# Retiming the layer-1 norm and joint-FFN hand-over: squares shared between two engines, an interleaved down-projection, and ordering edges for weight preparation

A Trainium2 kernel in Tile, reviewed for correctness before it was run.

## The reference

~~~python
import jax, jax.numpy as jnp
from jax import lax
import numpy as np
D_MODEL = 1024
BATCH = 1
SEQ = 1024
DEPTH = 2
N_MIXERS = 2
CONV_WIDTH = 31
POOL_WINDOWS = (2, 4, 8, 16)
N_POOL_GROUPS = len(POOL_WINDOWS)
POOL_GROUP_DIM = D_MODEL // N_POOL_GROUPS
D_FF = ((8 * D_MODEL // 3 + 255) // 256) * 256
N_ADA = 6
EPS = 1e-6
N_CONV_LAYERS = (DEPTH + 1) // 2
N_POOL_LAYERS = DEPTH // 2
kernel_name = "hybrid_conformer_conv_multiscale_pool_trunk"
def rms_norm(x, g):
    xf = x.astype(jnp.float32)
    y = xf * lax.rsqrt(jnp.mean(xf * xf, axis=-1, keepdims=True) + EPS)
    return (y * g.astype(jnp.float32)).astype(x.dtype)
def layer_norm(x, g, b):
    xf = x.astype(jnp.float32)
    mu = jnp.mean(xf, axis=-1, keepdims=True)
    var = jnp.mean(jnp.square(xf - mu), axis=-1, keepdims=True)
    y = (xf - mu) * lax.rsqrt(var + EPS)
    return (y * g.astype(jnp.float32) + b.astype(jnp.float32)).astype(x.dtype)
def modulate(h, shift, scale):
    return h * (1.0 + scale[:, None, :]) + shift[:, None, :]
def conformer_conv(h, w1, b1, w_dw, b_dw, ln_g, ln_b, w2, b2):
    u = h @ w1 + b1
    a, g = jnp.split(u, 2, axis=-1)
    u = a * jax.nn.sigmoid(g)
    u = lax.conv_general_dilated(
        u, w_dw[:, None, :].astype(u.dtype),
        window_strides=(1,), padding=[(CONV_WIDTH - 1, 0)],
        dimension_numbers=("NWC", "WIO", "NWC"),
        feature_group_count=D_MODEL) + b_dw
    u = jax.nn.silu(layer_norm(u, ln_g, ln_b))
    return u @ w2 + b2
def multiscale_pool(h, w_grp, ls):
    B, S, D = h.shape
    hf = h.astype(jnp.float32).reshape(B, S, N_POOL_GROUPS, POOL_GROUP_DIM)
    cs = jnp.cumsum(hf, axis=1)
    cs = jnp.concatenate([jnp.zeros_like(cs[:, :1]), cs], axis=1)
    t = jnp.arange(S)
    pooled = []
    for gi, w in enumerate(POOL_WINDOWS):
        lo = jnp.maximum(t + 1 - w, 0)
        win_sum = cs[:, t + 1, gi] - cs[:, lo, gi]
        cnt = (t + 1 - lo).astype(jnp.float32)
        pooled.append(win_sum / cnt[None, :, None])
    pooled = jnp.stack(pooled, axis=2)
    mixed = (pooled - hf).astype(h.dtype)
    y = jnp.einsum("bsgc,gcd->bsgd", mixed, w_grp).reshape(B, S, D)
    return y * ls
def swiglu_ffn(h, w_gate, w_up, w_down):
    return (jax.nn.silu(h @ w_gate) * (h @ w_up)) @ w_down
def setup_inputs(seed: int = 0) -> dict:
    key = jax.random.key(seed)
    ks = iter(jax.random.split(key, 32))
    D, F = D_MODEL, D_FF
    nrm = lambda shape, s: jax.random.normal(next(ks), shape, jnp.float32) * s
    return {
        "x": nrm((BATCH, SEQ, D), 1.0),
        "c": nrm((BATCH, D), 1.0),
        "ada_w": nrm((DEPTH, D, N_ADA * D), 0.5 * D ** -0.5),
        "ada_b": nrm((DEPTH, N_ADA * D), 0.01),
        "norm_mix_g": 1.0 + nrm((DEPTH, D), 0.02),
        "norm_ffn_g": 1.0 + nrm((DEPTH, D), 0.02),
        "conv_w1": nrm((N_CONV_LAYERS, D, 2 * D), D ** -0.5),
        "conv_b1": nrm((N_CONV_LAYERS, 2 * D), 0.01),
        "conv_wdw": nrm((N_CONV_LAYERS, CONV_WIDTH, D), CONV_WIDTH ** -0.5),
        "conv_bdw": nrm((N_CONV_LAYERS, D), 0.01),
        "conv_ln_g": 1.0 + nrm((N_CONV_LAYERS, D), 0.02),
        "conv_ln_b": nrm((N_CONV_LAYERS, D), 0.01),
        "conv_w2": nrm((N_CONV_LAYERS, D, D), D ** -0.5),
        "conv_b2": nrm((N_CONV_LAYERS, D), 0.01),
        "pool_w": nrm((N_POOL_LAYERS, N_POOL_GROUPS, POOL_GROUP_DIM, POOL_GROUP_DIM), POOL_GROUP_DIM ** -0.5),
        "pool_ls": 1.0 + nrm((N_POOL_LAYERS, D), 0.02),
        "ffn_w_gate": nrm((DEPTH, D, F), D ** -0.5),
        "ffn_w_up": nrm((DEPTH, D, F), D ** -0.5),
        "ffn_w_down": nrm((DEPTH, F, D), F ** -0.5),
        "final_g": 1.0 + nrm((D,), 0.02),
    }
def reference(x, c, ada_w, ada_b, norm_mix_g, norm_ffn_g,
              conv_w1, conv_b1, conv_wdw, conv_bdw, conv_ln_g, conv_ln_b,
              conv_w2, conv_b2, pool_w, pool_ls,
              ffn_w_gate, ffn_w_up, ffn_w_down, final_g):
    c_act = jax.nn.silu(c)
    for i in range(DEPTH):
        mod = c_act @ ada_w[i] + ada_b[i]
        sh_m, sc_m, g_m, sh_f, sc_f, g_f = jnp.split(mod, N_ADA, axis=-1)
        h = modulate(rms_norm(x, norm_mix_g[i]), sh_m, sc_m)
        j = i // N_MIXERS
        if i % N_MIXERS == 0:
            y = conformer_conv(h, conv_w1[j], conv_b1[j], conv_wdw[j], conv_bdw[j],
                               conv_ln_g[j], conv_ln_b[j], conv_w2[j], conv_b2[j])
        else:
            y = multiscale_pool(h, pool_w[j], pool_ls[j])
        x = x + (1.0 + g_m)[:, None, :] * y
        h = modulate(rms_norm(x, norm_ffn_g[i]), sh_f, sc_f)
        y = swiglu_ffn(h, ffn_w_gate[i], ffn_w_up[i], ffn_w_down[i])
        x = x + (1.0 + g_f)[:, None, :] * y
    return rms_norm(x, final_g)
_drawn_inputs = setup_inputs
def setup_inputs(seed=0):
    import zlib
    import numpy as np
    out = dict(_drawn_inputs(seed))
    spreads = {}
    factors = {'ada_b': 2.817,
     'norm_mix_g': 3.078,
     'norm_ffn_g': 2.879,
     'conv_b1': 8.0,
     'conv_bdw': 5.308,
     'conv_ln_g': 3.871,
     'conv_ln_b': 8.0,
     'conv_b2': 5.964,
     'pool_ls': 4.758,
     'final_g': 2.836}
    for name, (base, spread) in spreads.items():
        noise = np.random.default_rng([zlib.crc32(name.encode()), seed]).standard_normal(out[name].shape)
        drawn = base * np.exp(spread * noise) if base else spread * noise
        out[name] = __import__('jax').numpy.asarray(drawn.astype(out[name].dtype))
    for name, factor in factors.items():
        out[name] = (out[name] * factor).astype(out[name].dtype)
    return out
~~~

## The kernel before

This version passed the check below.

Parts that the change does not touch are left out, as marked.

~~~python
import math
from contextlib import ExitStack, contextmanager
import concourse.bass as bass
import concourse.tile as tile
from concourse import mybir
from concourse.masks import make_identity
from concourse._compat import with_exitstack
F32 = mybir.dt.float32
F32R = mybir.dt.float32r
I32 = mybir.dt.int32
AF = mybir.ActivationFunctionType
ALU = mybir.AluOpType
MUL, ADD, SUB = ALU.mult, ALU.add, ALU.subtract
P = 128
D = 1024
S = 1024
KT = D // P
F = 2816
NF = F // P
DEPTH = 2
CW = 31
HALO = CW - 1
WINDOWS = (2, 4, 8, 16)
PHALO = max(WINDOWS) - 1
ALIGN = 32
EPS = 1e-6
CHUNKS = ((0, 512), (512, 512))
CENTRED = (0, 2, 3, 1, 5, 6, 4, 7)
ENDS = ((0, 256), (256, 256))
GROUP = 2
W_BUFS = 9
RAW_BUFS = 4
ADA_BUFS = 2
BANKS = 6
FIRST = 4
SHARED = (5, 6)
PHASED = (7,)
PH = 4
SHIFTS = 8
PHTAPS = 29
PHLEN = 135
OUT_B = 3
LOAD = {"load": 9.0, "late": 5.0, "second": 11.0, "settle": 8.0, "mean": 7.0, "slow": 18.0, "next": 4.0}
AHEAD = 4
SLOWER = 0.08
STRETCH = 1.35
LATER = 300
WARM = (22, 10, 6)
COVER, EARLY_K, COVER_K = (0, 0, 2), 1, (4, 7)
FREE = 4
EARLY_X = 4
WARM_LAST = 5
PREPARED = 120
PLAIN, UNTIL = 4, 18
WHOLE = 6
T2_AT, T3_AT = ((0, 1), (0, 1), (0, 1), (1, 0)), ((1, 0), (0, 1), (1, 0), (1, 0))
TURNED = ((27,), (22, 23, 24, 25, 26, 27, 29))
SLOTS = (4, 6, 8, 10, 12, 13, 15, 17, 18, 20, 22, 24, 26, 28)
ORDER = ("w11", "w12", "s2", "s1", "s3", "s4", "w22")
MADE_AHEAD = 3
OUT_AT = 5
DELAY = {"stats": 2.75, "spread": 1.5}
DELAY_FIRST = {"stats": 2.75, "spread": 2.6}
DELAY_AMONG = {"stats": 2.75, "spread": 4.2}
DELAY_BEHIND = {"stats": 8, "spread": 4}
DELAY_WHOLE = {"stats": -2.0, "spread": 1.0}
DELAY_MIXED = {"stats": 3.4, "spread": 1.5}
MX_AT = (0, 1, 0, 1, 1, 0, 1, 0)
_COLS = {}
_n = 0
# ... lines 71 to 77 left out
NVEC = _n
NTAPS = CW * KT
class Chunk:
    def __init__(self, i):
        self.i = i
        self.t0, self.n = CHUNKS[i]
        self.width = HALO + self.n
        self.made = 0
PRICES = {
# ... lines 87 to 90 left out
class Engine:
    def __init__(self, eng, key, clock, prices, order):
        self.eng, self.key, self.clock, self.prices, self.order = eng, key, clock, prices, order
        self.spent = 0.0
# ... lines 95 to 108 left out
def trunk(ctx, tc, xT, c, vec, ada, adan, w1, w2, wgu, wdn, wdp, wdq, wpl, wph, out):
# ... lines 110 to 112 left out
    V_ = Engine(nc.vector, "V", clock, PRICES["V"], lambda i: order(i))
    G_ = Engine(nc.gpsimd, "G", clock, PRICES["G"], lambda i: order(i))
    S_ = Engine(nc.scalar, "S", clock, PRICES["S"], lambda i: order(i))
# ... lines 116 to 124 left out
    def order(ins):
        if behind[0] and last_mm[0] is not None:
            tc.add_manual_dep(ins.ins, last_mm[0], edge, reason="behind the products")
# ... lines 128 to 133 left out
    def load_next(dst, src):
        d = nc.sync.dma_start(dst, src)
        if last_load[0] is not None:
            tc.add_manual_dep(d.ins, last_load[0], edge, reason="loads in order")
# ... lines 138 to 142 left out
    cst = ctx.enter_context(tc.tile_pool(name="cst", bufs=1))
    firsts = ctx.enter_context(tc.tile_pool(name="firsts", bufs=KT))
    slots = ctx.enter_context(tc.tile_pool(name="slots", bufs=2 * KT))
    wts = ctx.enter_context(tc.tile_pool(name="wts", bufs=W_BUFS))
    raws = ctx.enter_context(tc.tile_pool(name="raws", bufs=RAW_BUFS))
    tmp = ctx.enter_context(tc.tile_pool(name="tmp", bufs=2))
    ps = ctx.enter_context(tc.tile_pool(name="ps", bufs=BANKS, space=bass.MemoryType.PSUM))
    kept = ctx.enter_context(tc.tile_pool(name="kept", bufs=1, space=bass.MemoryType.DRAM))
# ... lines 151 to 188 left out
    class Task:
        def __init__(self, gen, urgent=False, at=None, delay=None):
            self.delay = delay
            self.gen, self.done, self.urgent, self.until, self.mark = gen, False, urgent, 0.0, None
# ... lines 193 to 214 left out
    TMPW = max(n for _, n in CHUNKS)
    def slot(ch, name, dt=F32R):
        return slots.tile([P, ch.n], dt, tag=f"s{ch.i}", name=nm(name))
    def wslot(ch, name, dt=F32, first=0, n=0):
        t = slots.tile([P, ALIGN + ch.n], dt, tag=f"u{ch.i}", name=nm(name), bufs=KT)
# ... lines 220 to 225 left out
    def bank(name):
        return ps.tile([P, 512], F32, tag="mm", name=nm(name))
    def spare_bank(name):
        return ps.tile([P, 512], F32, tag="ca", name=nm(name), bufs=2)
    alt = [0]
    def output(name, spread):
        if spread:
            alt[0] += 1
# ... lines 234 to 236 left out
    def temp(n, name="t", bufs=0):
        t = tmp.tile([P, TMPW], F32, tag=name if bufs else "t", name=nm(name), bufs=bufs or 4)
        return t[:, :n]
    def window(n, name):
        t = tmp.tile([P, PHALO + TMPW], F32, tag="win", name=nm(name), bufs=3)
        return t[:, :n]
    def wide(name, dt=F32):
        return raws.tile([P, D], dt, tag="wide", name=nm(name), bufs=1)
    cact = wide("cact")
    vecs = cst.tile([P, NVEC], F32, name="vecs")
    spent = {name: cst.tile([P, 256], F32, name=name) for name in ("taps", "halos", "ccols")}
    wdw = spent["taps"][:, :NTAPS]
    x = [None, [cst.tile([P, B.n], F32, name=f"x_1_{k}") for k in range(KT)]]
    def x_first():
        return [firsts.tile([P, A.n], F32, tag="x", name=nm("x_0")) for _ in range(KT)]
# ... lines 252 to 254 left out
    crow = raws.tile([P, D], F32, tag="raw", name="crow")[0:1]
    nc.scalar.dma_start(crow, c)
    ones = cst.tile([P, P], F32, name="ones")
    V_.memset(ones, 1.0 / D)
    S_.activation(tmp.tile([P, 16], F32, tag="col0", name="first_act", bufs=1)[:, 0:1], ones[:, 0:1], AF.Silu)
    ident = cst.tile([P, P], F32, name="ident")
# ... lines 261 to 265 left out
    quarters = cst.tile([P, 4], F32, name="quarters")
# ... lines 267 to 273 left out
    mod = cst.tile([P, DEPTH * 6 * KT], F32, name="mod")
    gains = cst.tile([P, 4, DEPTH * KT], F32, name="gains")
# ... lines 276 to 282 left out
    def ada_load(src):
        w = raws.tile([P, D], F32, tag="ada", name=nm("adaw"), bufs=ADA_BUFS)
# ... lines 285 to 320 left out
    Q = D // 4
    def ada_columns(js):
# ... lines 323 to 326 left out
        for i, (j, k) in enumerate(todo):
# ... lines 328 to 341 left out
            if k == KT - 1:
                rows = tmp.tile([P, Q], F32, tag="rows", name=nm("rows"), bufs=1)
                S_.copy(rows, acc[:, :Q])
                if hold[0] is not None:
                    tc.add_manual_dep(S_.last.ins, st["silu"], edge, reason="behind the gate")
        held_back.append((j, rows))
    held_back = []
    def columns_done(j, rows, cols):
        for h in range(2):
            matmul(cols[:, 4 * h : 4 * h + 4], rows[:, h * P : h * P + P], quarters, start=True, stop=True)
# ... lines 352 to 362 left out
    def copied(ins):
        copies.append(ins)
        if hold[0] is not None:
            tc.add_manual_dep(ins, hold[0], edge, reason="behind the squares")
    def load_weight(src, n=D, load=nc.sync.dma_start, summed=False, low=None):
        raw = raws.tile([P, D], F32, tag="raw", name=nm("raw"))[:, :n]
        as_src = lambda t: t if len(src.shape) == 2 else t.rearrange("p (a b) -> p a b", a=src.shape[1])
        load(as_src(raw), src)
        hi, lo = (wts.tile([P, D], F32R, tag="w", name=nm("w"))[:, :n] for _ in range(2))
# ... lines 372 to 386 left out
    def rsqrt(v, y, t, first=0):
# ... lines 388 to 393 left out
        for _ in range(3):
# ... lines 395 to 399 left out
            yield
    def warm(count, home=None):
        if count:
            idle = (home or spare_bank)("idle")
            for _ in range(count):
                matmul(idle[:, :P], ones, ones, start=True, stop=True)
    def mean_rsqrt(acc, n, keep=False, tag="col1", warmed=0, more=(), cover=(int, int, int), first=0):
        count = n // P
        yield "stats"
        b = bank("var")
        parts = (acc, *more)
        cover[0]()
        for j, part in enumerate(parts):
            for i in range(count):
                matmul(b[:, i : i + 1], part[:, i * P : (i + 1) * P], ones[:, 0:1], start=not more or i + j == 0,
                       stop=part is parts[-1], **({"skip_group_check": True} if more else {}))
        warm(warmed)
        cover[1]()
        v, t = b[:, :count], b[:, 16 : 16 + count]
        V_.tensor_scalar(v, v, EPS, None, op0=ADD)
        col = tmp.tile([P, 16], F32, tag=tag, name=nm("col"), bufs=1)[:, :count]
        yield from rsqrt(v, col, t, first)
        yield "spread"
        r = spare_bank("rstd") if "taps_done" in st else bank("rstd")
        for i in range(count):
            matmul(r[:, i * P : (i + 1) * P], col[:, i : i + 1].broadcast_to([P, P]), ident, start=True, stop=True)
# ... lines 426 to 430 left out
        held = temp(n, "ny", 2)
        with tc.high_priority(offset=first):
            S_.copy(held, r)
        return held
    class Squares:
        def __init__(self, ch, psum=False):
            self.ch, self.acc, self.psum = ch, None, psum
        def add(self, k):
            ch = self.ch
            if self.acc is None:
                self.acc = bank("acc") if self.psum else temp(ch.n, "acc", 2)
                S_.activation(self.acc, x[ch.i][k], AF.Square)
            else:
                sq = temp(ch.n)
                S_.activation(sq, x[ch.i][k], AF.Square)
                was = self.acc
                if self.psum and k == KT - 1:
                    self.acc = temp(ch.n, "acc", 2)
                V_.tensor_tensor(self.acc, was, sq, op=ADD)
    def sum_sq(srcs, n, into=None, first=0):
        acc = None
        for s in srcs:
            if acc is None:
                acc = temp(n, "acc", 2) if into is None else into[:, :n]
                S_.activation(acc, s, AF.Square)
            else:
                sq = temp(n)
                with tc.high_priority(offset=first):
                    S_.activation(sq, s, AF.Square)
                V_.tensor_tensor(acc, acc, sq, op=ADD)
            yield
        return acc
    def xsub(ch, k, o, n):
        return x[ch.i][k][:, o : o + n]
    def rms(ch, keep=False):
        acc = yield from sum_sq(x[ch.i], ch.n)
        return (yield from mean_rsqrt(acc, ch.n, keep))
    def now(gen):
        while True:
# ... lines 470 to 473 left out
    def modulated(ch, l, ffn, h, rstd, k, lows=None):
# ... lines 475 to 479 left out
        if lows and k > 1:
            tc.add_manual_dep(V_.last.ins, lows[k - 2], edge, reason="in the products' order")
# ... lines 482 to 503 left out
    class Own:
        def __init__(self, src):
            self.src = src
    def own(unit_):
        return unit_[0], tuple(Own(w) for w in unit_[1])
    def run_units(cap, early):
        queue = [w for ws, _ in units for w in ws]
        loaded = list(early)
# ... lines 512 to 545 left out
    def conv_glu(ch, p, ba, bg, behind_=None):
# ... lines 547 to 549 left out
        if behind_ is not None:
            tc.add_manual_dep(S_.last.ins, behind_, edge, reason="behind the norm")
        V_.scalar_tensor_tensor(u[:, HALO:], ba, V("conv_b1", p), sg, op0=ADD, op1=MUL)
        if "tap" in st:
            tc.add_manual_dep(V_.last.ins, st["tap"], edge, reason="behind the taps given out so far")
        if ch.i == 0:
            G_.tensor_copy(uhalo[:, p, :], u[:, ch.n : ch.n + HALO])
    def conv_in(*todo, later=False):
# ... lines 558 to 584 left out
        unit(emit, *[w1[p, i] for p in tiles for i in range(2)])
    def conv_split(ch, p, early):
        def emit(take):
            conv_u(ch, p)
# ... lines 589 to 603 left out
    class Taps:
        def __init__(self, ch, p):
            self.ch, self.p, self.done, self.urgent = ch, p, False, False
            self.next, self.acc, self.part, self.busy = 0, None, None, 0
            tasks.append(self)
        def step(self, e):
# ... lines 610 to 615 left out
            if self.next < CW - 1:
# ... lines 617 to 637 left out
                elif self.part is None:
                    self.part = window(n, "pa")
                    G_.tensor_scalar(self.part, u[:, j : j + n], w(j), 0.0, op0=MUL, op1=ADD)
                    if st.get("behind norm"):
                        tc.add_manual_dep(G_.last.ins, st.pop("behind norm"), synced, reason="behind the norm")
# ... lines 643 to 661 left out
    class Phased:
        def __init__(self, i):
            self.i, self.p = i, PHASED[i]
        def load(self):
# ... lines 666 to 717 left out
    def silu_in_order(vs, rstd, hv, n):
        last = [None]
        def chained():
            if last[0] is not None:
                tc.add_manual_dep(V_.last.ins, last[0], edge, reason="as the products take them")
# ... lines 723 to 746 left out
    def layer_norm_silu(ch):
# ... lines 748 to 766 left out
        S_.activation(tmp.tile([P, 16], F32, tag="col0", name=nm("col"), bufs=1)[:, 0:1], acc[:, 0:1], AF.Silu)
# ... lines 768 to 781 left out
    def conv_out(ch, squares, behind=None):
# ... lines 783 to 788 left out
        def emit_of(ds):
            def emit(take):
# ... lines 791 to 800 left out
                if behind is not None and ds[-1] == KT - 1:
                    hold[0] = S_.last.ins.name
                    for ins in copies:
                        tc.add_manual_dep(ins, hold[0], edge, reason="behind the squares")
# ... lines 805 to 852 left out
    def pool_out(ch, l, pair, squares):
# ... lines 854 to 865 left out
        return emit, (wpl[pair] if ch.i else Own(wpl[pair]),)
    def update(ch, d, b, gate, l):
        xs = x[ch.i][d]
        V_.scalar_tensor_tensor(xs, b, gate[:, l * KT + d : l * KT + d + 1], xs, op0=MUL, op1=ADD)
    def ffn_p1(ch, l, f, pick, soon=False, home=None, first=0, every=4):
        def emit(take):
            h = st["h", ch.i]
# ... lines 873 to 882 left out
    def gated(ch, f, outs, soon=False, held=None, home=None):
# ... lines 884 to 888 left out
        else:
            g = raws.tile([P, D], F32R, tag="ada", name=nm("gpair"), bufs=ADA_BUFS)
# ... lines 891 to 895 left out
        for ins in held or ():
            tc.add_manual_dep(ins, st["silu"], edge, reason="behind the gate")
# ... lines 898 to 900 left out
    def ffn_first(ch, l, between):
        def emit(take):
# ... lines 903 to 915 left out
            wt = take()
            outs.append(output("up", False))
            for k in range(KT):
                products(outs[3], wt, k, h[k], k == 0, k == KT - 1)
# ... lines 920 to 925 left out
    def ffn_p2(ch, l, fs, pick):
        def emit(take):
# ... lines 928 to 930 left out
            for d0 in range(0, KT, step_):
                ds = range(d0, d0 + step_)
                bs = [output("dn", pick) for _ in ds]
                for i, (g, wt) in enumerate(zip(gs, wd)):
                    for d, b in zip(ds, bs):
                        products(b, wt, d, g, i == 0, i == len(gs) - 1)
                for d, b in zip(ds, bs):
                    update(ch, d, b, gate_f, l)
                pace()
        return emit, tuple(wdn[l, f] for f in fs)
    def ffn_four(ch, l, dp):
        def emit(take):
            wt = take()
            gs = [st["g", ch.i, f] for f in range(4)]
            for d in (2 * dp, 2 * dp + 1):
                b = output("dn", True)
                for i, g in enumerate(gs):
                    at = slice(i * 2 * P + (d % 2) * P, i * 2 * P + (d % 2 + 1) * P)
                    for j, (wp, a) in enumerate(((0, 0), (0, 1), (1, 0))):
                        matmul(b, wt[wp][:, at], g[a], start=i + j == 0, stop=i == 3 and j == 2)
                    if i == 1:
                        pace()
                update(ch, d, b, gate_f, l)
                pace()
        return emit, (wdq[dp],)
    def ffn(ch, l, pick, at_end=False, start=0, pend=None):
        us = []
        ends = [NF - n for n in range(0, NF - start, GROUP)][::-1]
        for f0, f1 in zip([start] + ends, ends):
            fs = list(range(f0, f1))
            for i, f in enumerate(fs):
                us.append(ffn_p1(ch, l, f, pick))
                if i == (len(fs) - 1 if fs[-1] == NF - 1 else 0) and pend is not None:
                    us.append(pend)
            last = at_end and fs[-1] == NF - 1
# ... lines 966 to 968 left out
    H = 256
    QUAD = D // 2
    LEFT, RIGHT = slice(0, H), slice(H, 2 * H)
    FRONT, BACK = slice(0, QUAD), slice(QUAD, D)
# ... lines 973 to 1000 left out
    class Pair:
        def __init__(self, ch, l, f, which):
            self.ch, self.l, self.f, self.which, self.made = ch, l, f, which, None
        def load(self):
            self.raws, self.srcs = [], []
            for i in range(2):
                raw = raws.tile([P, D], F32, tag="raw", name=nm("raw"))
# ... lines 1008 to 1012 left out
        def prepare(self, behind_rows=False):
# ... lines 1014 to 1017 left out
            def placed():
                if behind_rows:
                    tc.add_manual_dep(V_.last.ins, st["rows", self.ch.i], edge, reason="behind the combined rows")
# ... lines 1021 to 1025 left out
            def fresh():
                t = wts.tile([P, D], F32R, tag="w", name=nm("w"))
# ... lines 1028 to 1060 left out
    class Downs:
        def __init__(self, ch, l, fs, dps):
            self.ch, self.l, self.fs, self.dps = ch, l, fs, dps
            self.todo = [d for dp in dps for d in (2 * dp, 2 * dp + 1)]
            self.tiles, self.raw = {}, None
        def fetch(self):
            if self.raw is None:
                self.raw = raws.tile([P, D], F32, tag="raw", name=nm("raw")).rearrange("p (f d) -> p f d", f=2)
                src = wdn[self.l, self.fs[0] : self.fs[0] + 2].rearrange("f p d -> p f d")[:, :, self.dps[0] * 2 * P : (self.dps[1] + 1) * 2 * P]
                nc.sync.dma_start(self.raw, src)
        def load(self, dp):
# ... lines 1072 to 1076 left out
            wt = wts.tile([P, D], F32R, tag="w", name=nm("w")).rearrange("p (s f d) -> p s f d", s=2, f=2)
# ... lines 1078 to 1085 left out
        def slot(self, out=None):
# ... lines 1087 to 1097 left out
            pace()
    def ffn_pair(ch, l, me, following, downs, later, plain_first=False):
        def emit(take):
            wt = take()
# ... lines 1102 to 1174 left out
    def alone(downs, later=None):
        def emit(take):
            if later is not None:
                later.fetch()
            while downs.todo:
                downs.slot(lambda n: output(n, True))
                if later is not None and len(downs.todo) == 4:
                    later.load(later.dps[0])
            reserve[0] = 0
        return emit, ()
    def ffn_mixed(ch, l, plain, until, at_end=False, beside=None, beside_at=0):
        soon = plain == 2
        before = []
        for f in range(0, plain, 2):
            before += [ffn_p1(ch, l, f, True), ffn_p1(ch, l, f + 1, True, soon)]
            if f:
                before.insert(-1, own(ffn_p2(ch, l, [f - 2, f - 1], True)))
        mates = [Pair(ch, l, f, which) for f in range(plain, until, 2) for which in range(2)]
        mine, theirs = [None] * len(mates), []
        for i, f in enumerate(range(plain - 2, until - 2, 2)):
            first, second = Downs(ch, l, (f, f + 1), (0, 1)), Downs(ch, l, (f, f + 1), (2, 3))
            for at, d in ((2 * i + 1, first), (2 * i + 2, second)):
                if at < len(mates):
                    mine[at] = d
                else:
                    theirs.append(d)
        last, = theirs
        before.insert(-1, (lambda take: mine[1].fetch(), ()))
        paired = [(lambda take: mates[0].prepare(soon), ())]
        for i, me in enumerate(mates):
            if i + 1 == len(mates):
                paired.append((lambda take: reserve.__setitem__(0, 2), ()))
            paired.append(ffn_pair(ch, l, me, mates[i + 1] if i + 1 < len(mates) else None, mine[i], (mine + [last])[i + 1], soon and i == 0))
            if i == beside_at and beside is not None:
                paired.append((lambda take: T.__setitem__(beside[0], Task(beside[1]())), ()))
        paired.append((lambda take: last.load(last.dps[1]), ()))
        if at_end:
            return before, paired, [alone(last), ending(ch, l, [until - 2, until - 1])]
        rest = ffn(ch, l, True, at_end, until, ffn_p2(ch, l, [until - 2, until - 1], True))
        rest[1:1] = [alone(last)]
        rest[-3:-1] = rest[-2], rest[-3]
        for i in (4, -1):
            rest[i] = own(rest[i])
        return before, paired, rest
    class Joint(Pair):
        def __init__(self, l, f, which):
            super().__init__(B, l, f, which)
            self.parts, self.early = {}, False
        def halves(self, name, src, again=None):
            t = wts.tile([P, D], F32R, tag="w", name=nm("w"))
            hi, lo = self.parts[name] = t[:, FRONT], t[:, BACK]
            if again is not None:
                low_by_dma(src, hi, lo, again)
                return
            S_.copy(hi, src)
            V_.tensor_tensor(lo, src, f32(hi), op=SUB)
        def front(self):
            if "w11" not in self.parts:
                with tc.high_priority(offset=-PREPARED):
                    self.halves("w11", self.raws[0][:, FRONT])
                    self.halves("w12", self.raws[0][:, BACK], self.srcs[0][:, BACK] if self.early else None)
        def prepare(self):
            if self.made is not None:
# ... lines 1238 to 1241 left out
            def summed(a, b, tag="acc"):
                t = temp(QUAD, tag, 2)
                V_.tensor_tensor(t, a, b, op=ADD)
                return t
            with tc.high_priority(offset=-PREPARED):
                s1 = summed(a21, a22)
                s2 = summed(s1, a11)
# ... lines 1249 to 1251 left out
                self.halves("s4", summed(s2, a12))
                self.halves("w22", a22, self.srcs[1][:, BACK] if self.early else None)
            self.made = self.parts
    class JointDowns(Downs):
        def __init__(self, l, fs, dps, chs):
            super().__init__(None, l, fs, dps)
            self.todo = [(d, ch) for ch in chs for d in self.todo]
        def slot(self, out=None):
            d, ch = self.todo.pop(0)
            self.load(d // 2)
            wt = self.tiles[d // 2]
            b = (out or spare_bank)("dn")
            for i, f in enumerate(self.fs):
                g = st["g", ch.i, f]
                for j, (wp, a) in enumerate(((0, 0), (0, 1), (1, 0))):
                    matmul(b, wt[:, wp, i, (d % 2) * P : (d % 2 + 1) * P], g[a], start=i + j == 0, stop=i == 1 and j == 2)
            update(ch, d, b, gate_f, self.l)
            if d % 2 == 0:
                self.load(d // 2 + 1)
            pace()
    class Ring:
        def __init__(self):
            self.tiles, self.n, self.queue, self.made = None, 0, [], {}
        def make(self, count):
            if self.tiles is None:
                whole = [wts.tile([P, D], F32R, tag="w", name=nm("ring")) for _ in range(2)]
# ... lines 1278 to 1290 left out
    class Seven:
        def __init__(self, l, fs, half):
            self.l, self.fs, self.half = l, fs, half
            self.todo = [(block, j) for block in ORDER for j in range(2)]
            self.raw, self.sums, self.banks = None, None, {}
            ring.queue += [(self, block) for block in ORDER]
        def fetch(self):
# ... lines 1298 to 1300 left out
            if self.half == 0:
                raw = raws.tile([P, D], F32, tag="raw", name=nm("raw")).rearrange("p (f h d) -> p f h d", f=2, h=2)
# ... lines 1303 to 1353 left out
    def wholes():
        st["whole"] = []
        for h in st["h", 0]:
            t = slot(B, "whole", F32)
            V_.tensor_tensor(t, f32(h[0]), f32(h[1]), op=ADD)
            tc.add_manual_dep(V_.last.ins, st["low", 0], edge, reason="behind the rows")
            st["whole"].append(t)
            yield
    def joint_rows():
        half = KT // 2
        for name in ("t1", "t4"):
            st["kept", name] = [[kept.tile([P, 512], F32, name=nm(name)) for _ in range(2)] for _ in range(half)]
        st["kept", "front"] = [kept.tile([P, 512], F32, name=nm("front")) for _ in range(half)]
# ... lines 1367 to 1383 left out
        for k in range(half):
# ... lines 1385 to 1398 left out
            V_.scalar_tensor_tensor(q, a, -1.0, d, op0=MUL, op1=SUB)
            st["t2"].append(split(q, [wslot(B if k else A, n, F32R, at * ALIGN, 512) for n, at in zip(("t2hi", "t2lo"), T2_AT[k])]))
            V_.scalar_tensor_tensor(b, q, -1.0, b, op0=MUL, op1=SUB)
            yield
            st["t1"].append(split(a, [slot(B, n) for n in ("t1hi", "t1lo")]))
            keep("t1", k, st["t1"][k])
            yield
            st["t3"].append(split(e, [wslot(B if last else A, n, F32R, at * ALIGN, 512) for n, at in zip(("t3hi", "t3lo"), T3_AT[k])]))
            passing = lambda: slot(B, "t4") if k < half // 2 else tmp.tile([P, PHALO + TMPW], F32R, tag="win", name=nm("t4"), bufs=3)[:, :512]
            keep("t4", k, split(b, [passing() for _ in range(2)]))
            yield
            if last:
                second()
    def streamed(name, home):
        got = []
        for k in range(KT // 2):
            tiles = [slot(home, name) for _ in range(2)]
            for src, t in zip(st["kept", name][k], tiles):
                sync.dma_start(f32(t), src)
            got.append(tiles)
        return got
    def joint_unit(l, me, following, downs, later, first=False, last=False):
        def emit(take):
# ... lines 1422 to 1435 left out
            slots_at = () if first else SLOTS
            at = [0]
            def block(out, part, acts, start, came=None):
                for k, act in enumerate(acts):
                    cols = slice(k * P, (k + 1) * P)
                    if came is not None:
# ... lines 1442 to 1455 left out
            if up:
                sg = st["sg"]
                if "blocks" not in st:
                    g11, g21 = st["G"]
                    g22 = raws.tile([P, D], F32R, tag="raw", name=nm("gpair"))
                    st["blocks"] = {key: (g[:, FRONT], g[:, BACK]) for key, g in (("g11", g11), ("g21", g21), ("g22", g22))}
                    for key in ("t1", "t2", "t3", "t4"):
                        st["blocks"][key] = [firsts.tile([P, 512], F32R, tag="x", name=nm(key)) for _ in range(2)]
            block(a, "w11", ha[:half], True)
            S_.copy(ra, a)
            if x[0] is not None and not first:
                st["kept", "x"] = [kept.tile([P, 512], F32, name=nm("x")) for _ in range(KT)]
                for dst, t in zip(st["kept", "x"], x[0]):
                    sync.dma_start(dst, t)
                x[0] = None
# ... lines 1471 to 1481 left out
            if first:
                for each in downs:
                    while each.todo:
                        each.slot(lambda n: output(n, True))
                finish(T["rows"])
            pace()
            block(a, "s2", st["t2"], False)
            S_.copy(rb, a)
            block(right, "s1", st.pop("t1"), True)
            S_.copy(qb, right)
            t4 = streamed("t4", B)
            if following is not None:
                following.prepare()
                st["ahead"]()
            else:
                reserve[0] = 3
# ... lines 1498 to 1503 left out
            if later is not None and ring.tiles is None:
                minus = st["minus"] = tmp.tile([P, KT], F32, tag="minus", name="minus", bufs=1)
                V_.tensor_scalar(minus, gate_f[:, l * KT : (l + 1) * KT], -1.0, None, op0=MUL)
                s_ = wide("scaled")
                st["scaled"] = s_[:, :512], s_[:, 512:]
                st["pieces"] = [spent[n] for n in ("taps", "halos", "ccols")] + [tmp.tile([P, Q], F32, tag="rows", name=nm("piece"), bufs=1)]
# ... lines 1510 to 1517 left out
            if up and last:
                g12 = wts.tile([P, D], F32R, tag="w", name=nm("gpair"))
# ... lines 1520 to 1543 left out
            else:
                qa = temp(512)
                with tc.high_priority(offset=LATER):
                    V_.scalar_tensor_tensor(qa, a, -1.0, sg[3], op0=MUL, op1=MUL)
                    given("g21", qa)
            if up and last:
# ... lines 1550 to 1552 left out
                for t, src in zip(x[0], st["kept", "x"]):
                    d = nc.gpsimd.dma_start(t, src)
                    tc.add_manual_dep(d.ins, came[3], synced, reason="behind the streamed block")
            elif up:
                V_.scalar_tensor_tensor(qa, qb, -1.0, qa, op0=MUL, op1=SUB)
                given("t4", qa)
            pace()
        return emit, (me,)
    def ffn_joint(l, start):
        mates = [Joint(l, f, which) for f in range(start, NF, 2) for which in range(2)]
        whole = lambda f, chs: [JointDowns(l, (f, f + 1), dps, chs) for dps in ((0, 1), (2, 3))]
        mine = [whole(start - 2, (A,)), []]
        for f in range(start, NF - 2, 2):
            mine += [[Seven(l, (f, f + 1), half)] for half in range(2)]
        mine += [[each] for each in whole(NF - 2, (B, A))]
        mates[0].early = True
        for each in mine[0]:
            each.early = True
        def begin(take):
            mates[0].front()
            for each in mine[0]:
                for dp in each.dps:
                    each.load(dp)
        us = [(begin, ())]
        for i, me in enumerate(mates):
            later = mine[i + 1]
            us.append(joint_unit(l, me, mates[i + 1] if i + 1 < len(mates) else None, mine[i], later[0] if later else None,
                                 i == 0, i + 1 == len(mates)))
        (second,), (final,) = mine[-2:]
        return us, [alone(second, final), alone(final)]
    def ending(ch, l, fs):
        def scaled(k, o, n, rstd, eng):
            xs = xsub(ch, k, o, n)
            eng.tensor_tensor(xs, xs, rstd, op=MUL)
            (nc.scalar if k % 2 else nc.sync).dma_start(out[:, k, ch.t0 + o : ch.t0 + o + n], xs)
        def normed(o, n, parts, last):
            steps = mean_rsqrt(parts[0], n, not last, warmed=WARM_LAST if last else 0, more=parts[1:])
            for said in steps:
                if said in ("stats", "spread"):
                    yield
                if said == "spread":
                    break
            for k in range(KT):
# ... lines 1596 to 1663 left out
    for h in range(2):
        S_.activation(cact[:, h * 512 : h * 512 + 512], spread_c[h], AF.Silu, scale=float(D))
        tc.add_manual_dep(S_.last.ins, squared, edge, reason="behind the squares")
# ... lines 1667 to 1674 left out
    def ada_pair(k):
        w = [wts.tile([P, D], F32, tag="w", name=nm("adaw")) for _ in range(2)]
# ... lines 1677 to 1679 left out
    def behind_that(name, reason):
        tc.add_manual_dep(V_.last.ins, name, edge, reason=reason)
# ... lines 1682 to 1696 left out
    col = tmp.tile([P, 16], F32, tag="col1", name=nm("col"), bufs=1)[:, :count]
# ... lines 1698 to 1707 left out
    for k in range(KT + 1):
# ... lines 1709 to 1721 left out
        if k < KT:
# ... lines 1723 to 1737 left out
            else:
                first_hi = S_.last.ins.name
                raw = raws.tile([P, D], F32, tag="raw", name=nm("raw"))
                load_next(raw.rearrange("p (a b) -> p a b", a=2 * FIRST), w1k[0])
                wt = [wts.tile([P, D], F32R, tag="w", name=nm("w")) for _ in range(2)]
                S_.copy(wt[0], raw)
                S_.copy(rstd_a, r)
                tc.add_manual_dep(S_.last.ins, first_hi, edge, reason="the first tile reads the bank")
# ... lines 1746 to 1767 left out
    T = {}
# ... lines 1769 to 1853 left out
    unit(lambda take: stretch.__setitem__(0, 1.0))
    def pool_stats(ch, into=None):
        acc = yield from sum_sq(x[ch.i], ch.n, into)
        steps = st["spread", ch.i] = mean_rsqrt(acc, ch.n, True, "col2")
# ... lines 1858 to 1870 left out
    def pooled(us, ch, out_at):
# ... lines 1872 to 1874 left out
        for i, (e, ws) in enumerate(us):
            if i == out_at:
                need(("pool", ch.i))
                squares = Squares(ch)
                add(pool_out(ch, 1, q, squares) for q in range(2))
                if ch.i == 0:
                    ada_need((1, 3), (1, 4), (1, 5))
                put(("nf", ch.i), lambda: norm(ch, 1, True, ("hn", ch.i), True, squares), True, delay=DELAY_AMONG)
            unit(e, *ws)
        need(("nf", ch.i))
        unit(lambda take: st.__setitem__(("h", ch.i), st["hn", ch.i]))
    def put_eager(name, gen):
        def emit(take):
            T[name] = Task(gen(), False, 0)
            T[name].eager = True
            for _ in range(2):
                step(T[name], "V")
        unit(emit)
    def paired(ch, us):
        need(("T", ch.i))
        add(us)
    before, pairs, rest = ffn_mixed(B, 0, PLAIN, UNTIL)
    put(("T", 1), lambda: combined(B))
    add(before[:2])
    put(("stats", 0), lambda: pool_stats(A))
    add(before[2:])
    need(("stats", 0))
    paired(B, pairs)
    pooled(rest[:-1], A, OUT_AT)
    def stats_whole(ch):
        acc = yield from sum_sq(x[ch.i], ch.n, first=LATER)
        st["rstd", ch.i] = yield from mean_rsqrt(acc, ch.n, True, "col2", first=LATER)
    def given(key):
        return st.pop(key)
        yield
    def pool_whole(ch):
        while ("rstd", ch.i) not in st:
            yield "wait"
        st["spread", ch.i] = given(("rstd", ch.i))
        yield from pool(ch)
    def mixed_norm(squares):
        st["rstd", 1] = yield from mean_rsqrt(squares.acc, 512, True, first=LATER)
    squares_b = Squares(B)
    def mixer(pair):
        emit, ws = pool_out(B, 1, pair, squares_b)
        def until(take):
            forced[0] = True
# ... lines 1922 to 1925 left out
            if pair:
                T["nf", 1] = Task(mixed_norm(squares_b), True, delay=DELAY_MIXED)
                rows = T["rows"] = Task(joint_rows(), False, 0)
                rows.eager = True
        return until, ws
    home = lambda f: "pair" if f + 2 >= WHOLE else "wide" if f + 3 == WHOLE else None
    p1 = lambda f: ffn_p1(A, 1, f, True, f + 5 > WHOLE, home(f), LATER if f + 5 > WHOLE else 0, 2 if f == 1 else 4)
    def holding(u):
        def emit(take):
            u[0](take)
            reserve[0] = 2
        return emit, u[1]
    add([p1(0)])
    put_eager("wholes", wholes)
    add([rest[-1]])
    put(("stats", 1), lambda: stats_whole(B), True, delay=DELAY_WHOLE)
    put_eager(("pool", 1), lambda: pool_whole(B))
    four = [ffn_four(A, 1, dp) for dp in range(4)]
    add([p1(1), p1(2), p1(3), four[0], four[1], mixer(0), four[2], mixer(1), four[3], p1(4), holding(p1(5))])
    need(("nf", 1))
    joint, last = ffn_joint(1, WHOLE)
    add(joint)
    before, pairs, rest = ffn_mixed(B, 1, 2, WHOLE, True, ("final_a", lambda: final(A)))
    before[0] = own(before[0])
    add(before[:1])
    put_eager(("T", 1), lambda: combined(B, (A, A, B, B)))
    add(last[:1] + before[1:] + last[1:])
    paired(B, pairs)
    add(rest)
    run_units(W_BUFS, early)
def kernel(x, c, ada_w, ada_b, norm_mix_g, norm_ffn_g, conv_w1, conv_b1, conv_wdw, conv_bdw, conv_ln_g,
           conv_ln_b, conv_w2, conv_b2, pool_w, pool_ls, ffn_w_gate, ffn_w_up, ffn_w_down, final_g):
# ... lines 1958 to 1960 left out
    A = lambda a: np.ascontiguousarray(np.asarray(a))
# ... lines 1962 to 1995 left out
    for name, a in arrays.items():
        feed[f"in_{name}_dram"] = a
        args.append(nc.dram_tensor(f"in_{name}_dram", a.shape, mybir.dt.from_np(a.dtype), kind="ExternalInput").ap())
    args.append(nc.dram_tensor("out_0_dram", (P, KT, S), F32, kind="ExternalOutput").ap())
# ... lines 2000 to 2005 left out
~~~

## The change

The change shortens the stretch around the second chunk's last mixer and the joint FFN that follows. The last two squares of each sum move from ScalarE to VectorE, and the first four-tile down-projection accumulates its two outputs side by side so that the last gate tile has longer to arrive. The vector work that splits the first joint weights is put behind the reciprocal root, and that of the second behind the combined rows, so that it does not delay the critical chain. The pacing delays and the pace interval of one FFN tile are retuned to match.

~~~diff
--- before.py
+++ after.py
@@ -63,9 +63,9 @@
 DELAY_FIRST = {"stats": 2.75, "spread": 2.6}
 DELAY_AMONG = {"stats": 2.75, "spread": 4.2}
 DELAY_BEHIND = {"stats": 8, "spread": 4}
 DELAY_WHOLE = {"stats": -2.0, "spread": 1.0}
-DELAY_MIXED = {"stats": 3.4, "spread": 1.5}
+DELAY_MIXED = {"stats": 2.4, "spread": 1.0}
 MX_AT = (0, 1, 0, 1, 1, 0, 1, 0)
 _COLS = {}
 _n = 0
 for _name, _w in (
@@ -418,8 +418,9 @@
         v, t = b[:, :count], b[:, 16 : 16 + count]
         V_.tensor_scalar(v, v, EPS, None, op0=ADD)
         col = tmp.tile([P, 16], F32, tag=tag, name=nm("col"), bufs=1)[:, :count]
         yield from rsqrt(v, col, t, first)
+        st["rooted"] = V_.last.ins.name
         yield "spread"
         r = spare_bank("rstd") if "taps_done" in st else bank("rstd")
         for i in range(count):
             matmul(r[:, i * P : (i + 1) * P], col[:, i : i + 1].broadcast_to([P, P]), ident, start=True, stop=True)
@@ -432,28 +433,35 @@
         with tc.high_priority(offset=first):
             S_.copy(held, r)
         return held
     class Squares:
-        def __init__(self, ch, psum=False):
-            self.ch, self.acc, self.psum = ch, None, psum
+        def __init__(self, ch, psum=False, own=0):
+            self.ch, self.acc, self.psum, self.own = ch, None, psum, own
         def add(self, k):
             ch = self.ch
             if self.acc is None:
                 self.acc = bank("acc") if self.psum else temp(ch.n, "acc", 2)
                 S_.activation(self.acc, x[ch.i][k], AF.Square)
             else:
                 sq = temp(ch.n)
-                S_.activation(sq, x[ch.i][k], AF.Square)
+                if k >= KT - self.own:
+                    V_.tensor_tensor(sq, x[ch.i][k], x[ch.i][k], op=MUL)
+                else:
+                    S_.activation(sq, x[ch.i][k], AF.Square)
                 was = self.acc
                 if self.psum and k == KT - 1:
                     self.acc = temp(ch.n, "acc", 2)
                 V_.tensor_tensor(self.acc, was, sq, op=ADD)
-    def sum_sq(srcs, n, into=None, first=0):
+    def sum_sq(srcs, n, into=None, first=0, own=0):
         acc = None
-        for s in srcs:
+        for i, s in enumerate(srcs):
             if acc is None:
                 acc = temp(n, "acc", 2) if into is None else into[:, :n]
                 S_.activation(acc, s, AF.Square)
+            elif i >= len(srcs) - own:
+                sq = temp(n)
+                with tc.high_priority(offset=first):
+                    V_.tensor_tensor(sq, s, s, op=MUL)
             else:
                 sq = temp(n)
                 with tc.high_priority(offset=first):
                     S_.activation(sq, s, AF.Square)
@@ -941,17 +949,20 @@
     def ffn_four(ch, l, dp):
         def emit(take):
             wt = take()
             gs = [st["g", ch.i, f] for f in range(4)]
-            for d in (2 * dp, 2 * dp + 1):
-                b = output("dn", True)
+            both = (2 * dp, 2 * dp + 1)
+            for ds in (both,) if dp == 0 else ((d,) for d in both):
+                bs = [output("dn", True) for _ in ds]
                 for i, g in enumerate(gs):
-                    at = slice(i * 2 * P + (d % 2) * P, i * 2 * P + (d % 2 + 1) * P)
-                    for j, (wp, a) in enumerate(((0, 0), (0, 1), (1, 0))):
-                        matmul(b, wt[wp][:, at], g[a], start=i + j == 0, stop=i == 3 and j == 2)
+                    for d, b in zip(ds, bs):
+                        at = slice(i * 2 * P + (d % 2) * P, i * 2 * P + (d % 2 + 1) * P)
+                        for j, (wp, a) in enumerate(((0, 0), (0, 1), (1, 0))):
+                            matmul(b, wt[wp][:, at], g[a], start=i + j == 0, stop=i == 3 and j == 2)
                     if i == 1:
                         pace()
-                update(ch, d, b, gate_f, l)
+                for d, b in zip(ds, bs):
+                    update(ch, d, b, gate_f, l)
                 pace()
         return emit, (wdq[dp],)
     def ffn(ch, l, pick, at_end=False, start=0, pend=None):
         us = []
@@ -1205,9 +1216,9 @@
             if i + 1 == len(mates):
                 paired.append((lambda take: reserve.__setitem__(0, 2), ()))
             paired.append(ffn_pair(ch, l, me, mates[i + 1] if i + 1 < len(mates) else None, mine[i], (mine + [last])[i + 1], soon and i == 0))
             if i == beside_at and beside is not None:
-                paired.append((lambda take: T.__setitem__(beside[0], Task(beside[1]())), ()))
+                paired.append((lambda take: T.__setitem__(beside[0], Task(beside[1](), delay=DELAY_AMONG)), ()))
         paired.append((lambda take: last.load(last.dps[1]), ()))
         if at_end:
             return before, paired, [alone(last), ending(ch, l, [until - 2, until - 1])]
         rest = ffn(ch, l, True, at_end, until, ffn_p2(ch, l, [until - 2, until - 1], True))
@@ -1218,17 +1229,21 @@
         return before, paired, rest
     class Joint(Pair):
         def __init__(self, l, f, which):
             super().__init__(B, l, f, which)
-            self.parts, self.early = {}, False
+            self.parts, self.early, self.after = {}, False, None
+        def placed(self):
+            if self.after is not None:
+                tc.add_manual_dep(V_.last.ins, self.after, edge, reason="behind the rows")
         def halves(self, name, src, again=None):
             t = wts.tile([P, D], F32R, tag="w", name=nm("w"))
             hi, lo = self.parts[name] = t[:, FRONT], t[:, BACK]
             if again is not None:
                 low_by_dma(src, hi, lo, again)
                 return
             S_.copy(hi, src)
             V_.tensor_tensor(lo, src, f32(hi), op=SUB)
+            self.placed()
         def front(self):
             if "w11" not in self.parts:
                 with tc.high_priority(offset=-PREPARED):
                     self.halves("w11", self.raws[0][:, FRONT])
@@ -1241,8 +1256,9 @@
             a11, a12, a21, a22 = x1[:, FRONT], x1[:, BACK], x4[:, FRONT], x4[:, BACK]
             def summed(a, b, tag="acc"):
                 t = temp(QUAD, tag, 2)
                 V_.tensor_tensor(t, a, b, op=ADD)
+                self.placed()
                 return t
             with tc.high_priority(offset=-PREPARED):
                 s1 = summed(a21, a22)
                 s2 = summed(s1, a11)
@@ -1408,8 +1424,9 @@
             keep("t4", k, split(b, [passing() for _ in range(2)]))
             yield
             if last:
                 second()
+        st["rows", 1] = V_.last.ins.name
     def streamed(name, home):
         got = []
         for k in range(KT // 2):
             tiles = [slot(home, name) for _ in range(2)]
@@ -1490,8 +1507,10 @@
             block(right, "s1", st.pop("t1"), True)
             S_.copy(qb, right)
             t4 = streamed("t4", B)
             if following is not None:
+                if first:
+                    following.after = st["rows", 1]
                 following.prepare()
                 st["ahead"]()
             else:
                 reserve[0] = 3
@@ -1568,8 +1587,9 @@
         mates[0].early = True
         for each in mine[0]:
             each.early = True
         def begin(take):
+            mates[0].after = st["rooted"]
             mates[0].front()
             for each in mine[0]:
                 for dp in each.dps:
                     each.load(dp)
@@ -1901,9 +1921,9 @@
     need(("stats", 0))
     paired(B, pairs)
     pooled(rest[:-1], A, OUT_AT)
     def stats_whole(ch):
-        acc = yield from sum_sq(x[ch.i], ch.n, first=LATER)
+        acc = yield from sum_sq(x[ch.i], ch.n, first=LATER, own=2)
         st["rstd", ch.i] = yield from mean_rsqrt(acc, ch.n, True, "col2", first=LATER)
     def given(key):
         return st.pop(key)
         yield
@@ -1913,9 +1933,9 @@
         st["spread", ch.i] = given(("rstd", ch.i))
         yield from pool(ch)
     def mixed_norm(squares):
         st["rstd", 1] = yield from mean_rsqrt(squares.acc, 512, True, first=LATER)
-    squares_b = Squares(B)
+    squares_b = Squares(B, own=2)
     def mixer(pair):
         emit, ws = pool_out(B, 1, pair, squares_b)
         def until(take):
             forced[0] = True
@@ -1928,9 +1948,9 @@
                 rows = T["rows"] = Task(joint_rows(), False, 0)
                 rows.eager = True
         return until, ws
     home = lambda f: "pair" if f + 2 >= WHOLE else "wide" if f + 3 == WHOLE else None
-    p1 = lambda f: ffn_p1(A, 1, f, True, f + 5 > WHOLE, home(f), LATER if f + 5 > WHOLE else 0, 2 if f == 1 else 4)
+    p1 = lambda f: ffn_p1(A, 1, f, True, f + 5 > WHOLE, home(f), LATER if f + 5 > WHOLE else 0, 2 if f in (1, 4) else 4)
     def holding(u):
         def emit(take):
             u[0](take)
             reserve[0] = 2
~~~

## The check

The check is the build for the chip, then a run in the instruction-level simulator with its race detector on. The run must end, and the outputs must be finite and agree with the reference within bounds. The ways it can end:

A. it passes
B. a data race: two accesses to the same memory (SBUF, PSUM or DRAM) that nothing orders, a PSUM bank conflict among them
C. a semaphore race: a wait that different increments can meet, or an increment or clear that is not ordered with a wait and can change what the wait sees
D. deadlock or hang: instructions wait on each other for ever, whether the build finds the cycle, the simulator stops, or the run times out
E. NaN or inf turns up in an output or on the way
F. wrong values: finite, but they differ from the reference by more than the check allows
G. a read of memory that was never written or still holds another tile's data, or an access out of bounds
H. the build refuses the kernel: no space, an operand or instruction that the hardware rules do not allow, or a check of the builder such as low-precision accumulation
I. the chip stops the program with an error

## The review, before the run

**Ordering edges (least trusted).** `placed()` makes the newest vector instruction depend on `self.after`. An edge can only close a cycle if its target is emitted later, or waits for something later.
- `begin` reads `st["rooted"]` after `need(("nf", 1))`. The mixed norm has therefore passed `yield from rsqrt(...)`, and the key exists.
- `rsqrt` ends each pass with a `yield`, so `V_.last` may belong to another task on resumption. The name still denotes an already emitted vector instruction, so the worst outcome is a worse schedule.
- `st["rows", 1]` is assigned after the `for k` loop in `joint_rows`. The first joint unit calls `finish(T["rows"])` before `following.after = st["rows", 1]`, so the loop and `second()` have run. Later units skip this because it is guarded by `if first`.
- `Pair.prepare` reads the same key for the later `combined(B, ...)`. That task starts after the joint units, and `need(("T", 1))` precedes its reader. If it writes the key, it does so later. If it did not, the old value would still be a legal earlier instruction.
- `placed()` follows a vector instruction directly in both `halves` and `summed`. The `low_by_dma` path returns before it.

**Slots held longer by those edges.** `S_.copy(hi, src)` may take a `w` slot while `lo` waits for the root or the rows. Both targets were emitted earlier, and tiles of one tag are first written in code order. The rows therefore cannot wait for a slot that a later preparation took. The `acc` tag (two buffers) serves the squares first and the joint sums afterwards, as before. The forward edges in the file (`copies` behind `hold[0]`, `held` behind `st["silu"]`) are not extended.

**`ffn_four`, dp == 0.** Two `output("dn", True)` banks are open at once.
- Each is a full `[P, 512]` fp32 bank, so one group's `start` cannot clear the other's written bits. The PSUM page of the Trainium skill makes that clearing bank-wide.
- Each bank gets 4 × 3 = 12 products. `start` holds only at i = j = 0 and `stop` at i = 3, j = 2. `at` is recomputed for each `d`.
- `pace()` runs with both banks open. If the outputs alternate, one sits in `ca` (2 buffers) and one in `mm` (6). The pending statistics can ask for one `var` in `mm` and later one `rstd` in `ca`. The free `ca` bank covers the latter, its previous user having been emitted earlier. A second `ca` request in the same pace would be dangerous, but no pending task seems to make one, and `warmed` is 0.
- The conditional parses as `(both,)` or the generator of single tuples. Both updates follow the last product.

**Squares on VectorE.** `V_.tensor_tensor(sq, x[ch.i][k], x[ch.i][k], op=MUL)` writes all of `sq` before the add reads it.
- Both inputs are one SBUF tile, so they start in the same quadrant. Tile orders it after the `update` of `x`.
- `k >= KT - own` selects 6 and 7. With `own=0` nothing changes, and k = 0 still initialises `acc`.
- The squares are fp32 either way, so the numerics barely move.
- `len(srcs)` needs a sequence. The visible callers pass lists. A hidden caller passing a generator would stop the build, which is a small risk.

**Delays and pacing.** `DELAY_MIXED`, `delay=DELAY_AMONG` and `every` = 2 for f = 4 only move where generator steps are emitted. `DELAY_AMONG` has both keys, and `Task` already accepts `delay`. Issuing statistics early makes TensorE wait but skips no dependency. The final norm of A has three paired units before the ending, so its `col1` tile should be free before B's norm needs it.

**Synchronisation.** No semaphore is written by hand, and no sync edge is removed. The manual edges join vector instructions with no visible data dependency, so they should not displace a real one.

Chances: A 0.74, B 0.04, C 0.01, D 0.10, E 0.01, F 0.03, G 0.02, H 0.05, I 0.00.

Forecast: A

## The result

The version gave wrong values.

~~~text
output 0 (1, 1024, 1024): relative error 5.248e-02 (under 2e-2 is asked for); farthest at (0, 637, 87): 4.461950302124023 for 5.79768180847168
~~~

## The repair

A later version passed the same check. Against the failing version:

~~~diff
--- before.py
+++ after.py
@@ -455,18 +455,19 @@
         acc = None
         for i, s in enumerate(srcs):
             if acc is None:
                 acc = temp(n, "acc", 2) if into is None else into[:, :n]
                 S_.activation(acc, s, AF.Square)
             elif i >= len(srcs) - own:
                 sq = temp(n)
                 with tc.high_priority(offset=first):
                     V_.tensor_tensor(sq, s, s, op=MUL)
+                V_.tensor_tensor(acc, acc, sq, op=ADD)
             else:
                 sq = temp(n)
                 with tc.high_priority(offset=first):
                     S_.activation(sq, s, AF.Square)
                 V_.tensor_tensor(acc, acc, sq, op=ADD)
             yield
         return acc
     def xsub(ch, k, o, n):
         return x[ch.i][k][:, o : o + n]
~~~

## Why

The fault is a branch of `sum_sq` that computes a square and never adds it. The change put a new `elif` in front of the old `else`:

`elif i >= len(srcs) - own:`
`    sq = temp(n)`
`    with tc.high_priority(offset=first):`
`        V_.tensor_tensor(sq, s, s, op=MUL)`

The accumulation `V_.tensor_tensor(acc, acc, sq, op=ADD)` is not common code after the branches. In the version before the change it stands inside `else`, and after the branches only the `yield` stands at the level of the loop body. The new branch did not get its own copy. After it the loop yields and the next trip takes a fresh `sq`.

The branch runs in one printed place: `stats_whole`, with `sum_sq(x[ch.i], ch.n, first=LATER, own=2)`. `put(("stats", 1), lambda: stats_whole(B), ...)` starts it for chunk B. `x[1]` has `KT` = 8 tiles. Trip i = 0 writes `acc`, trips 1 to 5 take the `else` and add, and trips 6 and 7 square and drop the result. `acc` then covers 6 × 128 = 768 of 1024 channels.

`mean_rsqrt` contracts `acc` with `ones`, which hold `1.0 / D`, so the divisor is still 1024. If the channels have about equal power, the mean square comes out at about 6/8 of the true value. `rstd` is then about sqrt(8/6) ≈ 1.155 times too large. It is stored in `st["rstd", 1]`, and `pool_whole` hands it to `pool(B)`. The normalised input of layer 1's pooling mixer is thus some 15 % too large for every token of chunk B. It enters chunk B's residual and what is computed from it.

This fits the tool's message. The values are finite and wrong by a moderate amount, a relative error of 5.248e-02 for output 0. The farthest element is at token 637, inside chunk B, which is tokens 512 to 1023. Nothing earlier objected: the dropped `sq` is an ordered write that nobody reads.

The other edited accumulator, `Squares.add`, is right. Its `if k >= KT - self.own` encloses only the two ways to make `sq`, and the add into `self.acc` follows both. Printed callers of `sum_sq` that pass no `own` are unaffected, because `i >= len(srcs)` is never true.

The repair adds one line to the new branch, `V_.tensor_tensor(acc, acc, sq, op=ADD)`. All eight squares then enter `acc`, which cures the fault rather than silencing the check. It is the whole difference between the failing and the passing version. The interleaved `ffn_four`, the edges through `st["rooted"]` and `st["rows", 1]`, the delays and the pace interval all stay as they were, so none of them caused this result.

The evidence does not give the error of each chunk, and the figure 5.248e-02 is not derived here from the 15 %.

## On a chip

Yes, a chip would give wrong values too, because the instructions that add the last two squares are missing from the program itself. This rests on the code; no run on a chip is shown.

## The review in hindsight

What went wrong is an omission. The sentence "`V_.tensor_tensor(sq, x[ch.i][k], x[ch.i][k], op=MUL)` writes all of `sq` before the add reads it" is true of `Squares.add`, where an add does follow both branches. The review never looked for that add in `sum_sq`; the one point it makes about `sum_sq` alone is that `len(srcs)` needs a sequence. Its conclusion "The squares are fp32 either way, so the numerics barely move" does not hold for `sum_sq`, and F got 0.03.

The code showed the fault before any run. The diff hunk ends at the `else` branch's `S_.activation(sq, s, AF.Square)`, but the version before prints the next lines. The `ADD` is indented with the `else` body and `yield` one level out. Asking who reads the `sq` of the new `elif` would have found no reader.

The review put its distrust in the ordering edges and the banks. The one-line repair passes with all of those unchanged, so its conclusion that they are safe held in this check. Its attention was spent there rather than on the arithmetic of the loop.

## What to carry to other kernels

When a branch is added to a loop that accumulates, find the line that does the accumulating and check by its indentation whether the new branch reaches it. For every tile a new branch writes, name the instruction that reads it: here a result with no reader passed the build and the race detector and showed in the comparison with the reference. When the same edit is made in two similar routines, trace each separately; here `Squares.add` had its add after the branches and `sum_sq` had it inside one of them.
